# A change to a kernel

A Trainium2 kernel in raw Bass. Each change is traced through the code before it is run; then its result is given, and at the end why.

## The inputs

From the reference program:

~~~python
D_MODEL = 1024
BATCH = 1
SEQ = 2048
DEPTH = 1
D_INNER = 2 * D_MODEL
ATTN_HEADS = 16
ATTN_HEAD_DIM = 64
D_ATTN = ATTN_HEADS * ATTN_HEAD_DIM
DILATED_PATTERNS = ((128, 1), (512, 4), (2048, 16))
ATTN_BLOCK = 128
D_SSM = D_INNER - D_ATTN
SSM_HEAD_DIM = 64
SSM_HEADS = D_SSM // SSM_HEAD_DIM
SSM_GROUPS = 2
D_STATE = 128
CONV_K = 4
CHUNK = 128
D_CONV = D_SSM + 2 * SSM_GROUPS * D_STATE
D_IN_PROJ = 4 * D_ATTN + D_SSM + D_CONV + SSM_HEADS
NORM_EPS = 1e-6
DT_MIN = 1e-3
DT_MAX = 1e-1
kernel_name = 'hymba_dilated_attn_mamba2_hybrid'
_drawn_inputs = setup_inputs
def setup_inputs(seed: int = 0) -> dict:
    key = jax.random.key(seed)
    ks = jax.random.split(key, 12)
    f32 = jnp.float32
    x = jax.random.normal(ks[0], (BATCH, SEQ, D_MODEL), f32)
    norm_pre_w = 1.0 + 0.1 * jax.random.normal(ks[1], (DEPTH, D_MODEL), f32)
    w_in = jax.random.normal(ks[2], (DEPTH, D_MODEL, D_IN_PROJ), f32) * D_MODEL ** -0.5
    conv_w = jax.random.normal(ks[3], (DEPTH, CONV_K, D_CONV), f32) * CONV_K ** -0.5
    conv_b = 0.02 * jax.random.normal(ks[4], (DEPTH, D_CONV), f32)
    dt0 = jnp.exp(jax.random.uniform(ks[5], (DEPTH, SSM_HEADS), f32, math.log(DT_MIN), math.log(DT_MAX)))
    dt_bias = dt0 + jnp.log(-jnp.expm1(-dt0))
    a_log = jnp.log(jax.random.uniform(ks[6], (DEPTH, SSM_HEADS), f32, 1.0, 16.0))
    d_skip = 1.0 + 0.1 * jax.random.normal(ks[7], (DEPTH, SSM_HEADS), f32)
    ssm_norm_w = 1.0 + 0.1 * jax.random.normal(ks[8], (DEPTH, D_SSM), f32)
    w_out = jax.random.normal(ks[9], (DEPTH, D_INNER, D_MODEL), f32) * D_INNER ** -0.5
    norm_post_w = 1.0 + 0.1 * jax.random.normal(ks[10], (DEPTH, D_MODEL), f32)
    return {'x': x, 'norm_pre_w': norm_pre_w, 'w_in': w_in, 'conv_w': conv_w, 'conv_b': conv_b,
            'dt_bias': dt_bias, 'a_log': a_log, 'd_skip': d_skip, 'ssm_norm_w': ssm_norm_w,
            'w_out': w_out, 'norm_post_w': norm_post_w}
def setup_inputs(seed=0):
    import zlib
    import numpy as np
    out = dict(_drawn_inputs(seed))
    spreads = {}
    factors = {'conv_b': 2.979}
    for name, (base, spread) in spreads.items():
        noise = np.random.default_rng([zlib.crc32(name.encode()), seed]).standard_normal(out[name].shape)
        drawn = base * np.exp(spread * noise) if base else spread * noise
        out[name] = __import__('jax').numpy.asarray(drawn.astype(out[name].dtype))
    for name, factor in factors.items():
        out[name] = (out[name] * factor).astype(out[name].dtype)
    return out
~~~

## The kernel

This version passes the check below. Parts that the changes do not touch are left out, as marked.

~~~python
from contextlib import ExitStack
import numpy as np
import concourse.bass as bass
from concourse import mybir
ALU = mybir.AluOpType
ACT = mybir.ActivationFunctionType
F32 = mybir.dt.float32
F32R = mybir.dt.float32r
I32 = mybir.dt.int32
P = 128
SEQ = 2048
D_MODEL = 1024
HEADS = 16
HEAD_DIM = 64
D_ATTN = HEADS * HEAD_DIM
D_SSM = 1024
SSM_HEADS = 16
SSM_GROUPS = 2
HEADS_PER_GROUP = SSM_HEADS // SSM_GROUPS
D_STATE = 128
CONV_K = 4
CHUNK = 128
CHUNKS = SEQ // CHUNK
# ... lines 24 to 29 left out
TT = SEQ // P
# ... lines 31 to 33 left out
V_COL, G_COL, Z_COL = 2 * D_ATTN, 3 * D_ATTN, 4 * D_ATTN
# ... lines 35 to 57 left out
D_X0 = Z_COL + D_SSM
D_B0 = D_X0 + D_SSM
CLASSES = 4
def project(nc, dram, x, norm_pre_w, w_in, conv_w, conv_b):
    with ExitStack() as ctx:
        def sb(name, shape, dt=F32):
            return ctx.enter_context(nc.sbuf_tensor(name, shape, dt))
        def sem(name):
            return ctx.enter_context(nc.semaphore(name))
# ... lines 67 to 75 left out
        tok = sb("tok_tile", [P, TT, P])
        ident = sb("ident", [P, P])
# ... lines 78 to 86 left out
        mm = [ctx.enter_context(nc.psum_tensor(f"mm{i}", [P, BANK], F32)) for i in range(TB)]
        turn = [ctx.enter_context(nc.psum_tensor(f"turn{i}", [P, BANK], F32)) for i in range(4)]
        x_in = [sem(f"x_in{b}") for b in range(2)]
# ... lines 90 to 144 left out
        with nc.Block() as block:
# ... lines 146 to 192 left out
            def _(pool):
# ... lines 194 to 196 left out
                pool.affine_select(out=ident[:, :], in_=ident[:, :], compare_op=ALU.not_equal, fill=1.0,
                                   base=0, pattern=[[-1, P]], channel_multiplier=1).then_inc(consts_made, 1)
# ... lines 199 to 354 left out
            def _(pe):
                def multiply(pair, b, tb):
# ... lines 357 to 361 left out
                    for k in range(KT):
                        pe.matmul(mm[tb][:, :], w_hi[b][:, k, :], u_hi[:, k, block_cols(tb)], start=(k == 0), stop=False)
                        pe.matmul(mm[tb][:, :], w_hi[b][:, k, :], u_lo[:, k, block_cols(tb)], start=False, stop=False)
                        last = pe.matmul(mm[tb][:, :], w_lo[b][:, k, :], u_hi[:, k, block_cols(tb)],
                                         start=False, stop=(k == KT - 1))
                    last.then_inc(product[tb], 1)
                def turn_tile(kind, pair, b):
                    n = turn_index(kind, pair, b)
                    pe.wait_ge(fm_made[b], pair + 1)
                    for q in range(TB):
                        if not (isinstance(n, int) and n == 0):
                            pe.wait_ge(tok_made, (n - 1) * TB + q + 1)
                        for i in range(4):
                            tt = 4 * q + i
                            last = pe.transpose(turn[q][:, i * P:(i + 1) * P], fm[b][:, tt * P:(tt + 1) * P],
# ... lines 377 to 379 left out
                for i in range(TT):
                    pe.wait_ge(normed, i + 1)
                    for h in range(2):
                        if i >= 2:
                            pe.wait_ge(u_lo_made, 2 * (i - 2) + h + 1)
                        for k in range(4):
                            last = pe.transpose(turn[2 * (i % 2) + h][:, k * P:(k + 1) * P],
# ... lines 387 to 397 left out
                pe.transpose(turn[0][:, 0:rows], tap_rows[:, :], ident[0:rows, 0:rows]).then_inc(taps_turned, 1)
# ... lines 399 to 403 left out
                        for k, r, bb in turned_in(kind, pair, previous):
                            if bb == 1 - b:
                                if kind == "v" and isinstance(pair, int):
                                    pe.wait_ge(taps_halved, 1)
                                turn_tile(k, r, bb)
# ... lines 409 to 414 stand in the diff
SPAN = 128
UNITS = CLASSES * CLASS_BLOCKS + TT
# ... lines 417 to 440 stand in the diff
        dist, rem = masked[0][:, :].bitcast(I32), masked[1][:, :].bitcast(I32)
        count, near = masked[2], masked[3]
        cls_out = [sb(f"cls_out{b}", [P, CLASSES, CLASS_BLOCKS, WIDE]) for b in range(2)]
        cls_nat = [sb(f"cls_nat{b}", [P, CLASSES, CLASS_BLOCKS, WIDE]) for b in range(2)]
        nat_out = [sb(f"nat_out{b}", [P, TT, HEAD_DIM]) for b in range(2)]
        nat_min = [sb(f"nat_min{b}", [P, TT]) for b in range(2)]
        nat_sum = [sb(f"nat_sum{b}", [P, TT]) for b in range(2)]
        both_min = sb("both_min", [P, TT])
        drop = sb("drop", [P, 2, TT])
        weight = sb("weight", [P, 2, TT])
        part_sum = sb("part_sum", [P, 2, TT])
        denom = sb("denom", [P, TT])
        inv_denom = sb("inv_denom", [P, TT])
        scale = sb("scale", [P, 2, TT])
# ... lines 455 to 461 stand in the diff
                 for room in (part_a, part_b) for i in range(4)]
        dt_raw, size, expd, one_plus, log1, gap, is_tiny, keep = rooms
        dt, cum = (merged[:, 0:TT // 2, :, :].rearrange("p a b c -> p (a b c)")[:, i * SEG_LEN:(i + 1) * SEG_LEN]
                   for i in range(2))
        by_segment = "h (s j) -> s h j"
        dt_cols = sb("dt_cols", [P, 3])
        ps_s = [ctx.enter_context(nc.psum_tensor(f"ps_s{i}", [P, BANK], F32)) for i in range(S_BANKS)]
        ps_t = [ctx.enter_context(nc.psum_tensor(f"ps_t{i}", [P, BANK], F32)) for i in range(2)]
        ps_o = [ctx.enter_context(nc.psum_tensor(f"ps_o{i}", [P, BANK], F32)) for i in range(2)]
        ps_x = ctx.enter_context(nc.psum_tensor("ps_x", [P, BANK], F32))
        made = sem("made")
        masks_made = sem("masks_made")
        raw_in = {x: sem(f"{x}_in") for x in "qk"}
        high_made = {x: sem(f"{x}_high_made") for x in "qk"}
        split = {x: sem(f"{x}_split") for x in "qk"}
# ... lines 477 to 484 left out
        weighed = sem("weighed")
# ... lines 486 to 493 left out
        stored = sem("stored")
# ... lines 495 to 505 left out
        class Unit:
            def __init__(self, p):
                self.b, self.s = divmod(p, UNITS)
                self.group = self.s // GROUP
                if self.s < CLASS_UNITS:
                    n, c = divmod(self.s, CLASSES)
                    self.blocks = n + 1
                    self.q = q_class[self.b][:, c, n * P:(n + 1) * P]
                    self.k = [k[self.b][:, c * CLASS_LEN:c * CLASS_LEN + self.blocks * P] for k in (k_high, k_rest)]
                    self.mask = class_mask[:, CLASS_LEN - self.blocks * P:]
                    self.v = [v_cls[self.b][:, c * CLASS_BLOCKS + j, :] for j in range(self.blocks)]
                    self.min = cls_out[self.b][:, c, n, HEAD_DIM + 1:HEAD_DIM + 2]
                    self.sum = cls_out[self.b][:, c, n, HEAD_DIM:HEAD_DIM + 1]
                else:
                    n = self.s - CLASS_UNITS
                    first = max(n - 1, 0)
                    self.blocks = n + 1 - first
                    self.q = q_parts[self.b][:, n * P:(n + 1) * P]
                    self.k = [k[self.b][:, :].rearrange("p (c n i) -> p n c i", c=CLASSES, i=SHARE)[:, first:n + 1, :, :]
                              for k in (k_high, k_rest)]
                    self.mask = near_mask[:, :, :, :].rearrange("p n c i -> p (n c i)")[:, 2 * P - self.blocks * P:]
                    self.v = [v_nat[self.b][:, j, :] for j in range(first, n + 1)]
                    self.min = nat_min[self.b][:, n:n + 1]
                    self.sum = nat_sum[self.b][:, n:n + 1]
                self.width = self.blocks * P
        STEPS = 2 * UNITS
# ... lines 532 to 557 left out
        def copy_probs(eng, pair, p, copy):
            u, base = unit[p], pair * STEPS
# ... lines 560 to 593 left out
        with nc.Block() as block:
            @block.sync
            def _(sp):
                feat, tok = dram["feat"], dram["tok"]
# ... lines 598 to 614 left out
                def load_head(head, b, is_last=False):
# ... lines 616 to 629 left out
                    if b == 1:
                        wait(sp, x_read, (head - 1) * (TB // 2) + 1)
                        sp.dma_start(g[:, :], feat[bass.ds((head - 1) * HEAD_DIM + G_COL, P), :]).then_inc(g_in, 16)
                sp.dma_start(dt_raw, dram["dt"].rearrange(by_segment, s=SEGS)).then_inc(dt_in, 16)
                for j, src in enumerate((dt_bias, a_log)):
                    sp.dma_start(dt_cols[:, j:j + 1], src.rearrange("a h -> h a").unsqueeze(0)
                                 .broadcast_to([SEGS, SSM_HEADS, 1]), allow_slow_non_contiguous=True).then_inc(dt_in, 16)
                load_qk(0)
                load_head(0, 0)
                load_head(1, 1)
                for pair in range(1, HEADS // 2 - 1):
                    load_head(pair * 2, 0)
# ... lines 642 to 649 stand in the diff
                    sp.dma_start(dram["attn"][D_ATTN - P:D_ATTN, cols], gated[:, cols]).then_inc(last_out, 16)
# ... lines 651 to 656 stand in the diff
                pool.wait_ge(made, 3)
                pool.affine_select(out=ident[:, :], in_=ident[:, :], compare_op=ALU.not_equal, fill=1.0,
                                   base=0, pattern=[[-1, P]], channel_multiplier=1).then_inc(made, 1)
                pool.affine_select(out=near_mask[:, :, :, :], in_=near_mask[:, :, :, :], compare_op=ALU.is_ge, fill=BIG,
                                   base=SPAN - P, pattern=[[P, 2], [1, CLASSES], [CLASSES, SHARE]],
                                   channel_multiplier=-1).then_inc(made, 1)
                pool.wait_ge(made, 5)
                pool.affine_select(out=near_mask[:, :, :, :], in_=near_mask[:, :, :, :], compare_op=ALU.is_ge, fill=BIG,
                                   base=P, pattern=[[-P, 2], [-1, CLASSES], [-CLASSES, SHARE]],
                                   channel_multiplier=1).then_inc(made, 1)
# ... lines 667 to 672 stand in the diff
                def head_turn(head, b, has_before=True, has_next=True):
                    if has_before:
                        merge(pool, head - 1, 1 - b)
                    if has_next:
                        wait(pool, scored, head * UNITS)
                        if has_before:
                            pool.wait_ge(merge_part, head * 3)
                        for x in "qk":
                            pool.wait_ge(high_made[x], (head + 2) * TB)
                            take_rest(pool, x, 1 - b)
                            if x == "q":
                                pool.wait_ge(split[x], head + 2)
# ... lines 685 to 703 left out
            def _(dve):
# ... lines 705 to 758 left out
                def mask(pair, p):
                    u, base = unit[p], pair * STEPS
# ... lines 761 to 823 left out
                def body(pair):
                    if is_first(pair):
                        mask(pair, 0)
                        mask(pair, 1)
                        mask(pair, 2)
                    for p in range(STEPS):
                        ahead(mask, pair, p, 3)
                        if p % 4 != 2:
# ... lines 832 to 837 stand in the diff
                for n in range(4):
                    gate_read(n, HEADS // 2 - 1, last_banks[n])
            @block.scalar
            def _(act):
                def take_high(x, b, n, head):
                    if n == 0:
                        act.wait_ge(raw_in[x], (head + 1) * 32)
                        wait(act, scored, (head - 1) * UNITS)
# ... lines 846 to 848 left out
                act.activation(dt_cols[:, 2:3], dt_cols[:, 1:2], ACT.Exp).then_inc(dt_exped, 1)
# ... lines 850 to 856 left out
                def exponentiate(pair, p):
                    u, base = unit[p], pair * STEPS
# ... lines 859 to 890 left out
                def body(pair):
                    if is_first(pair):
                        exponentiate(pair, 0)
                    for p in range(STEPS):
                        ahead(exponentiate, pair, p, 1)
                        if p % 4 == 2:
                            copy_probs(act, pair, p, lambda o, i: act.activation(o, i, ACT.Copy))
# ... lines 898 to 904 stand in the diff
                    u, base = unit[p], pair * STEPS
                    if u.s == 0:
                        pe.wait_ge(split["q"], pair * 2 + u.b + 1)
                        pe.wait_ge(split["k"], pair * 2 + u.b + 1)
                        pe.wait_ge(q_sorted, pair * 2 + u.b + 1)
                    wait(pe, masked_made, base + bank_user(p) + 1)
# ... lines 911 to 913 left out
                def turn_probs(pair, p):
                    u, base = unit[p], pair * STEPS
                    pe.wait_ge(exped, base + p + 1)
                    wait(pe, probs_t_made[p % 2], pair * (STEPS // 2) + p // 2)
                    for j in range(u.blocks):
                        last = pe.transpose(ps_t[p % 2][:, j * P:(j + 1) * P], probs[p % RING][:, j * P:(j + 1) * P],
                                            ident[:, :])
                    last.then_inc(probs_turned, 1)
                def weigh(pair, p):
# ... lines 923 to 928 left out
                    for j in range(u.blocks):
                        last = pe.matmul(ps_o[u.group % 2][:, (u.s % GROUP) * HEAD_DIM:(u.s % GROUP + 1) * HEAD_DIM],
# ... lines 931 to 933 left out
                def turn_merged(n, pair, bank=ps_x):
# ... lines 935 to 937 left out
                    for j in range(TT // TB):
                        last = pe.transpose(bank[:, j * P:(j + 1) * P],
                                            merged[:, n * 4 + j, :, :].rearrange("p b f -> p (b f)"), ident[:, :])
                    last.then_inc(gate_turned, 1)
                def turn_dt():
                    pe.wait_ge(cum_made, 1)
                    for j, src in enumerate((cum, dt)):
                        for a in range(2):
                            last = pe.transpose(ps_x[:, (2 * j + a) * P:(2 * j + a + 1) * P],
# ... lines 947 to 962 left out
                        side(pair, p)
                pe.wait_ge(made, 7)
                loop_pairs(body)
                for p in range(STEPS - 2, STEPS):
                    weigh(HEADS // 2 - 1, p)
# ... lines 968 to 974 stand in the diff
        def sem(name):
# ... lines 976 to 1030 stand in the diff
        group = [slice(g * GW, (g + 1) * GW) for g in range(SSM_GROUPS)]
        heads_of = [slice(g * HEADS_PER_GROUP, (g + 1) * HEADS_PER_GROUP) for g in range(SSM_GROUPS)]
        y_flat = y[:, :, :].rearrange("p h d -> p (h d)")
        def spread(ap, n):
            return ap.unsqueeze(2).broadcast_to([P, ap.shape[1], n])
        def cum_of(c):
            return cum_tok[:, c, :]
        with nc.Block() as block:
            @block.sync
            def _(sp):
                def load_w_out(tiles):
                    for t in tiles:
                        sp.dma_start(wo_raw[:, t, :], w_out[t * P:(t + 1) * P, :]).then_inc(wo_in[t], 16)
                def tokens(c):
                    return slice(c * CHUNK, (c + 1) * CHUNK)
                def load_cum(c):
                    wait(sp, "seg_made", c)
                    wait(sp, "small_made", c)
                    sp.dma_start(cum_b[:, :, :].rearrange("p h l -> p (h l)"), dram["cum"][c:c + 1, :]
                                 .broadcast_to([P, SSM_HEADS * CHUNK])).then_inc(S["cum_in"], 16)
                def load_bc(c):
                    wait(sp, "cb_done", c)
                    wait(sp, "off_done", c)
                    sp.dma_start(bc_t[:, :, :], dram["feat"][D_B0:D_B0 + 4 * P, :]
                                 .rearrange("(q n) t -> n q t", n=P)[:, :, tokens(c)]).then_inc(S["bc_in"], 16)
                def load_b(c):
                    wait(sp, "states_done", c)
                    sp.dma_start(b_tok[:, :, :].rearrange("p g n -> p (g n)"), dram["tok"][tokens(c), D_B0:D_B0 + 2 * P])\
                      .then_inc(S["b_in"], 16)
                def load_xs(c):
                    wait(sp, "y_skip", c)
                    sp.dma_start(xs[:, :, :].rearrange("p h d -> p (h d)"), dram["tok"][tokens(c), D_X0:D_X0 + D_SSM])\
                      .then_inc(S["xs_in"], 16)
                def load_z(c):
                    wait(sp, "y_squared", 2 * c)
                    sp.dma_start(z2[:, :], dram["tok"][tokens(c), Z_COL:Z_COL + D_SSM]).then_inc(S["z_in"], 16)
                def load_attn(c):
                    wait(sp, "attn_lo_made", c)
                    sp.dma_start(attn_t[:, :, :], dram["attn"].rearrange("(k p) t -> p k t", p=P)[:, :, tokens(c)])\
                      .then_inc(S["attn_in"], 16)
                def load_residual(c):
                    wait(sp, "out_added", c)
                    sp.dma_start(x_res[:, :], x[tokens(c), :]).then_inc(S["x_in"], 16)
# ... lines 1074 to 1092 stand in the diff
                sp.dma_start(post_w[:, :], norm_post_w.broadcast_to([P, D_MODEL])).then_inc(S["post_in"], 16)
                load_residual(0)
                load_z(1)
                load_cum(2)
                load_bc(2)
                load_xs(2)
                load_b(2)
                load_attn(1)
                for c in range(1, CHUNKS):
                    if c + 1 < CHUNKS:
                        load_z(c + 1)
                    if c + 2 < CHUNKS:
                        load_cum(c + 2)
# ... lines 1106 to 1108 left out
                    if c + 2 < CHUNKS:
                        load_bc(c + 2)
                        load_xs(c + 2)
                        load_b(c + 2)
                    if c + 1 < CHUNKS:
                        load_attn(c + 1)
                store(LAST - 1)
                load_residual(LAST)
                store(LAST)
# ... lines 1118 to 1132 stand in the diff
                    pool.tensor_tensor(x_dt[:, :, :], xs[:, :, :], spread(dt_tok[:, c, :], HEAD_DIM), ALU.mult)\
                        .then_inc(S["x_dt_made"], 1)
                def x_to_end(c):
                    pool.wait_ge(S["grown_made"], c + 1)
                    pool.wait_ge(S["x_dt_made"], c + 1)
                    wait(pool, "states_done", c)
                    pool.tensor_tensor(x_end[:, :, :], x_dt[:, :, :], spread(grown[:, 1, :], HEAD_DIM), ALU.mult)\
                        .then_inc(S["x_end_made"], 1)
                def x_skip(c):
                    if c == 0:
                        pool.wait_ge(S["rows_in"], 32)
                    pool.tensor_tensor(xs[:, :, :], xs[:, :, :], spread(skip[:, :], HEAD_DIM), ALU.mult)\
                        .then_inc(S["skipped"], 1)
# ... lines 1146 to 1155 left out
                    pool.tensor_tensor(rstd[:, 0:2], mean[:, 0:2], minus_half[:, 0:2], ALU.pow).then_inc(S["y_rstd"], 1)
                def attn_low(c):
                    wait(pool, "out_done", 2 * c)
                    pool.wait_ge(S["attn_hi_made"], c + 1)
                    pool.tensor_tensor(mix_lo[:, 0:KA, :], attn_t[:, :, :], mix_hi[:, 0:KA, :].bitcast(F32),
                                       ALU.subtract).then_inc(S["attn_lo_made"], 1)
                def out_root(c):
                    pool.wait_ge(S["out_squared"], 2 * (c + 1))
                    pool.tensor_tensor(mean[:, 2:3], ssq[:, 2:3], ssq[:, 3:4], ALU.add).then_inc(S["out_mean"], 1)
                    pool.wait_ge(S["out_mean"], 2 * c + 1)
                    pool.tensor_scalar(mean[:, 3:4], mean[:, 2:3], 1.0 / D_MODEL, EPS, ALU.mult, ALU.add)\
                        .then_inc(S["out_mean"], 1)
                    pool.wait_ge(S["out_mean"], 2 * c + 2)
                    pool.tensor_tensor(rstd[:, 2:3], mean[:, 3:4], minus_half[:, 2:3], ALU.pow).then_inc(S["out_rstd"], 1)
                def add_residual(c):
# ... lines 1171 to 1176 stand in the diff
                fade(0)
                for c in range(CHUNKS):
                    if c < LAST:
                        x_times_dt(c + 1)
                    y_root(c)
                    if c < LAST:
# ... lines 1183 to 1195 left out
            def _(dve):
# ... lines 1197 to 1206 left out
                def small_exponents(c):
                    dve.wait_ge(S["cum_in"], (c + 1) * 16)
                    wait(dve, "grown_made", c)
                    last = cum_b[:, :, CHUNK - 1:CHUNK].rearrange("p h a -> p (h a)")
                    dve.tensor_copy(small[:, 0, :], last)
                    dve.tensor_tensor(small[:, 1, :], last, cum_of(c), ALU.subtract)
                    dve.tensor_copy(small[:, 2, :], cum_of(c)).then_inc(S["small_made"], 1)
                def segments(c):
                    wait(dve, "diag_done", c)
                    dve.tensor_tensor(decay[:, :, :], cum_b[:, :, :], spread(cum_of(c), CHUNK), ALU.subtract)\
                       .then_inc(S["seg_made"], 1)
                    dve.wait_ge(S["seg_made"], c + 1)
                    dve.tensor_scalar(decay[:, :, :], decay[:, :, :], 0.0, None, ALU.min).then_inc(S["seg_bounded"], 1)
                def weigh(c):
                    dve.wait_ge(S["cb_done"], c + 1)
                    dve.tensor_tensor(cb[:, :, :], ps_cb[:, 0:SSM_GROUPS * CHUNK].rearrange("p (g l) -> p g l", l=CHUNK),
                                      causal[:, :].unsqueeze(1).broadcast_to([P, SSM_GROUPS, CHUNK]), ALU.mult)\
                       .then_inc(S["cb_made"], 1)
# ... lines 1225 to 1231 stand in the diff
                    dve.wait_ge(S["off_done"], c + 1)
                    dve.wait_ge(S["grown_made"], c + 1)
                    wait(dve, "y_turned", c)
                    for g in range(SSM_GROUPS):
                        dve.tensor_tensor(y[:, heads_of[g], :], ps_y[g][:, :].rearrange("p (h d) -> p h d", d=HEAD_DIM),
                                          spread(grown[:, 2, heads_of[g]], HEAD_DIM), ALU.mult).then_inc(S["y_off_made"], 1)
                    dve.wait_ge(S["skipped"], c + 1)
                    dve.wait_ge(S["y_off_made"], 2 * (c + 1))
                    dve.tensor_tensor(y[:, :, :], y[:, :, :], xs[:, :, :], ALU.add).then_inc(S["y_skip"], 1)
                def new_state(c):
                    dve.wait_ge(S["states_done"], c + 1)
                    dve.wait_ge(S["state_faded"], c + 1)
# ... lines 1244 to 1257 left out
                def out_scale(c):
                    if c == 0:
                        dve.wait_ge(S["post_in"], 16)
                    dve.wait_ge(S["out_rstd"], c + 1)
                    for h in range(2):
                        half = slice(h * BANK, (h + 1) * BANK)
                        dve.scalar_tensor_tensor(out=o_tok[:, half], in0=o_tok[:, half], scalar=rstd[:, 2:3],
                                                 in1=post_w[:, half], op0=ALU.mult, op1=ALU.mult)\
                           .then_inc(S["out_scaled"], 1)
                def mix_low(c):
                    for h in range(2):
                        dve.wait_ge(S["mix_hi_made"], 2 * c + h + 1)
# ... lines 1270 to 1278 stand in the diff
                take_low(PORTION[0])
                for c in range(CHUNKS):
                    diag_and_gate(c)
                    if c < LAST:
                        small_exponents(c + 1)
                        segments(c + 1)
# ... lines 1285 to 1300 left out
            def _(act):
# ... lines 1302 to 1308 left out
                def grow(c):
                    act.wait_ge(S["small_made"], c + 1)
                    wait(act, "state_faded", c)
                    act.activation(grown[:, :, :], small[:, :, :], ACT.Exp).then_inc(S["grown_made"], 1)
                def exp_decay(c):
                    act.wait_ge(S["seg_bounded"], c + 1)
                    act.activation(decay[:, :, :], decay[:, :, :], ACT.Exp).then_inc(S["decayed"], 1)
# ... lines 1316 to 1325 left out
                def mix_high(c):
                    act.wait_ge(S["attn_in"], (c + 1) * 16)
                    wait(act, "out_done", c * 2)
                    act.activation(mix_hi[:, 0:KA, :], attn_t[:, :, :], ACT.Copy).then_inc(S["attn_hi_made"], 1)
                    act.wait_ge(S["y_turned"], c + 1)
                    for h in range(2):
                        act.activation(mix_hi[:, KA + 4 * h:KA + 4 * h + 4, :],
                                       ps_turn[h][:, :].rearrange("p (k t) -> p k t", t=P), ACT.Copy)\
                           .then_inc(S["mix_hi_made"], 1)
                def out_read(c, h):
                    act.wait_ge(S["out_done"], 2 * c + h + 1)
                    if h == 0:
                        wait(act, "stored", c * 16)
# ... lines 1339 to 1346 stand in the diff
                    if c < LAST:
                        grow(c + 1)
                    scale_y(c)
                    if c < LAST:
                        exp_decay(c + 1)
# ... lines 1352 to 1364 left out
            def _(pe):
                def project(c, h):
# ... lines 1367 to 1378 left out
                    for kk in range(KO):
# ... lines 1380 to 1383 left out
                        last = pe.matmul(ps_out[h][:, :], mix_lo[:, kk, :], wo_hi[:, kk, cols_h],
                                         start=False, stop=(kk == KO - 1))
                    last.then_inc(S["out_done"], 1)
                def mix_b_and_c(c):
                    pe.wait_ge(S["bc_in"], (c + 1) * 16)
                    wait(pe, "state_made", c)
                    for g in range(SSM_GROUPS):
                        last = pe.matmul(ps_cb[:, g * CHUNK:(g + 1) * CHUNK], bc_t[:, g, :], bc_t[:, SSM_GROUPS + g, :],
                                         start=True, stop=True)
                    last.then_inc(S["cb_done"], 1)
                def read_state(c):
                    wait(pe, "state_made", c)
                    wait(pe, "y_diag_made", c)
                    for g in range(SSM_GROUPS):
                        last = pe.matmul(ps_y[g][:, :], bc_t[:, SSM_GROUPS + g, :],
                                         state[:, heads_of[g], :].rearrange("p h d -> p (h d)"), start=True, stop=True)
                    last.then_inc(S["off_done"], 1)
                def chunk_states(c):
# ... lines 1402 to 1404 left out
                    for g in range(SSM_GROUPS):
                        last = pe.matmul(ps_state[g][:, :], b_tok[:, g, :],
                                         x_end[:, heads_of[g], :].rearrange("p h d -> p (h d)"), start=True, stop=True)
                    last.then_inc(S["states_done"], 1)
                def diagonal(c):
# ... lines 1410 to 1412 left out
                    for h in range(SSM_HEADS):
                        at = (h % HEADS_PER_GROUP) * HEAD_DIM
                        last = pe.matmul(ps_y[h // HEADS_PER_GROUP][:, at:at + HEAD_DIM], decay[:, h, :], x_dt[:, h, :],
                                         start=True, stop=True)
                    last.then_inc(S["diag_done"], 1)
                def turn(c):
                    pe.wait_ge(S["y_scaled"], 2 * (c + 1))
                    wait(pe, "mix_lo_made", 2 * c)
                    for kk in range(KA):
                        last = pe.transpose(ps_turn[kk // 4][:, (kk % 4) * P:(kk % 4 + 1) * P],
# ... lines 1423 to 1442 left out
def hybrid_layer_kernel(nc, x, norm_pre_w, w_in, conv_w, conv_b, dt_bias, a_log, d_skip, ssm_norm_w, w_out,
                        norm_post_w, out):
    def scratch(name, shape):
        return nc.dram_tensor(name, shape, F32, kind="Internal").ap()
    dram = {
        "feat": scratch("feat", (FT * P, SEQ)),
        "tok": scratch("tok", (SEQ, FT * P)),
        "dt": scratch("dt_scratch", (SSM_HEADS, SEQ)),
        "cum": scratch("cum_scratch", (CHUNKS, SSM_HEADS * CHUNK)),
# ... lines 1452 to 1461 stand in the diff
    import numpy as _np
    import concourse.bacc as _bacc
    from concourse import mybir as _mybir
    from concourse.bass_utils import run_bass_kernel_spmd as _run
    nc = _bacc.Bacc("TRN2", target_bir_lowering=False, num_devices=1)
    arrays, args = {}, []
    for name in _INS:
        a = _np.ascontiguousarray(inputs[name])
        arrays[f"in_{name}_dram"] = a
        args.append(nc.dram_tensor(f"in_{name}_dram", a.shape, _mybir.dt.from_np(a.dtype), kind="ExternalInput").ap())
    args.append(nc.dram_tensor("out_dram", (1, SEQ, D_MODEL), F32, kind="ExternalOutput").ap())
# ... lines 1473 to 1475 left out
~~~

## The check

Each version is built for the chip and then run in the instruction-level simulator with its race detector on. The run must end, and the outputs must be finite and agree with the reference within bounds. A version can fail by a data race, a semaphore race, a deadlock, NaN or inf, wrong values, a read of memory that it has not written, or a refusal by the build. The simulator fills memory that was never written with NaN and refuses most reads of bytes that still belong to an earlier tile. The race detector takes semaphore waits and drains, with what follows from them, as order. Queue order serves between TensorE's matmuls and transposes, except in the row-tile case below; on another engine it does not order a compute instruction's write after an earlier compute instruction's read, whatever the distance. It also counts as data races, when nothing orders them, two engines on one PSUM bank and 32-partition quadrant, reads included; two matmuls from different row tiles of one tiling mode into one bank and quadrant; and two Pool instructions in which different Q7 cores both read or both write the same 16 partitions, the cores being counted from each operand's start partition. A wait on an engine's compute instruction covers its earlier compute instructions. Most reads of SBUF or PSUM bytes last written under another tensor's name are refused, padding included.

## Change 1, to the kernel above

~~~diff
--- before.py
+++ after.py
@@ -409,6 +409,9 @@
                 segment_steps(pe, step)
                 for tb in range(TB):
                     multiply(PAIRS, 0, tb)
+KO = 2 * D_MODEL // P
+KA = D_ATTN // P
+WO_AHEAD = 12
 CLASS_LEN = SEQ // CLASSES
 CLASS_BLOCKS = CLASS_LEN // P
 SHARE = P // CLASSES
@@ -417,24 +420,57 @@
 CLASS_UNITS = CLASSES * CLASS_BLOCKS
 GROUP = 8
 WIDE = HEAD_DIM + 2
-def attend(nc, dram, dt_bias, a_log, cum_tok, dt_tok):
+class EarlyScan:
+    def __init__(self, nc, ctx):
+        def sb(name, shape, dt=F32):
+            return ctx.enter_context(nc.sbuf_tensor(name, shape, dt))
+        self.cum_tok = sb("cum_tok", [P, CHUNKS, SSM_HEADS])
+        self.dt_tok = sb("dt_tok", [P, CHUNKS, SSM_HEADS])
+        self.ident = sb("ident_c", [P, P])
+        self.causal = sb("causal", [P, P])
+        self.minus_half = sb("minus_half", [P, 4])
+        self.skip = sb("skip", [P, SSM_HEADS])
+        self.norm_w = sb("norm_w", [P, KA])
+        self.cum_b = sb("cum_b", [P, SSM_HEADS, CHUNK])
+        self.xs = sb("xs", [P, SSM_HEADS, HEAD_DIM])
+        self.b_tok = sb("b_tok", [P, SSM_GROUPS, D_STATE])
+        self.bc_t = sb("bc_t", [P, 2 * SSM_GROUPS, CHUNK])
+        self.state = sb("state", [P, SSM_HEADS, HEAD_DIM])
+        self.small = sb("small", [P, 3, SSM_HEADS])
+        self.grown = sb("grown", [P, 3, SSM_HEADS])
+        names = ("made rows_in post_in wo_hi_made wo_lo_made xs_in z_in b_in bc_in cum_in attn_in x_in "
+                 "small_made grown_made seg_made seg_bounded decayed cb_done cb_made weighed_made x_dt_made "
+                 "x_end_made skipped states_done off_done y_off_made state_faded state_made y_skip diag_done "
+                 "y_diag_made y_gated y_squared mean_made y_rstd y_scaled y_turned mix_hi_made mix_lo_made "
+                 "attn_hi_made attn_lo_made out_done out_squared out_mean out_rstd out_scaled out_added stored").split()
+        self.sems = {n: ctx.enter_context(nc.semaphore("c_" + n)) for n in names}
+        self.wo_in = [ctx.enter_context(nc.semaphore(f"c_wo_in{t}")) for t in range(KO)]
+        with nc.sbuf_tensor("wo_raw", [P, KO, D_MODEL], F32) as self.wo_raw, \
+             nc.sbuf_tensor("seg", [P, SSM_HEADS, CHUNK], F32) as self.seg:
+            pass
+def attend(nc, dram, dt_bias, a_log, early, w_out, d_skip, ssm_norm_w):
     with ExitStack() as ctx:
         def sb(name, shape, dt=F32):
             return ctx.enter_context(nc.sbuf_tensor(name, shape, dt))
         def sem(name):
             return ctx.enter_context(nc.semaphore(name))
         S_BANKS, RING = 3, 4
+        cum_tok, dt_tok, S = early.cum_tok, early.dt_tok, early.sems
+        raw = {x: sb(f"raw_{x}", [P, SEQ]) for x in "qk"}
+        q_parts, q_class, k_high, k_rest, v_nat, v_cls = [], [], [], [], [], []
+        for b in range(2):
+            q_parts.append(sb(f"q_parts{b}", [P, SEQ], F32R))
+            q_class.append(sb(f"q_class{b}", [P, CLASSES, CLASS_LEN], F32R))
+            k_high.append(sb(f"k_high{b}", [P, SEQ], F32R))
+            k_rest.append(sb(f"k_rest{b}", [P, SEQ], F32R))
+            if b == 0:
+                g = sb("g", [P, SEQ])
+                gated = sb("gated", [P, SEQ])
+            v_nat.append(sb(f"v_nat{b}", [P, TT, HEAD_DIM]))
+            v_cls.append(sb(f"v_cls{b}", [P, CLASS_UNITS, HEAD_DIM]))
         ident = sb("ident_b", [P, P])
         near_mask = sb("near_mask", [P, 2, CLASSES, SHARE])
         class_mask = sb("class_mask", [P, CLASS_LEN])
-        raw = {x: sb(f"raw_{x}", [P, SEQ]) for x in "qk"}
-        q_parts = [sb(f"q_parts{b}", [P, SEQ], F32R) for b in range(2)]
-        q_class = [sb(f"q_class{b}", [P, CLASSES, CLASS_LEN], F32R) for b in range(2)]
-        k_high = [sb(f"k_high{b}", [P, SEQ], F32R) for b in range(2)]
-        k_rest = [sb(f"k_rest{b}", [P, SEQ], F32R) for b in range(2)]
-        g = sb("g", [P, SEQ])
-        v_nat = [sb(f"v_nat{b}", [P, TT, HEAD_DIM]) for b in range(2)]
-        v_cls = [sb(f"v_cls{b}", [P, CLASS_UNITS, HEAD_DIM]) for b in range(2)]
         masked = [sb(f"masked{r}", [P, BANK]) for r in range(RING)]
         probs = [sb(f"probs{r}", [P, BANK]) for r in range(RING)]
         probs_t = [sb(f"probs_t{r}", [P, BANK]) for r in range(RING)]
@@ -455,7 +491,6 @@
         part_a = sb("part_a", [P, TT, HEAD_DIM])
         part_b = sb("part_b", [P, TT, HEAD_DIM])
         merged = sb("merged", [P, TT, 2, HEAD_DIM])
-        gated = sb("gated", [P, SEQ])
         SEGS = P // SSM_HEADS
         SEG_LEN = SEQ // SEGS
         rooms = [room[:, :, :].rearrange("p a b -> p (a b)")[:, i * SEG_LEN:(i + 1) * SEG_LEN]
@@ -642,8 +677,26 @@
                     load_head(pair * 2 + 1, 1)
                 load_head(HEADS - 2, 0)
                 load_head(HEADS - 1, 1, is_last=True)
+                def load_w_out(tiles):
+                    for t in tiles:
+                        sp.dma_start(early.wo_raw[:, t, :], w_out[t * P:(t + 1) * P, :]).then_inc(early.wo_in[t], 16)
+                first = slice(0, CHUNK)
+                sp.dma_start(early.cum_b[:, :, :].rearrange("p h l -> p (h l)"), dram["cum"][0:1, :]
+                             .broadcast_to([P, SSM_HEADS * CHUNK])).then_inc(S["cum_in"], 16)
                 sp.wait_ge(split["k"], HEADS)
+                sp.wait_ge(weighed, (HEADS - 1) * UNITS)
+                load_w_out(range(0, WO_AHEAD // 2))
                 relayout(HEADS - 1, 1)
+                sp.dma_start(early.bc_t[:, :, :], dram["feat"][D_B0:D_B0 + 4 * P, :]
+                             .rearrange("(q n) t -> n q t", n=P)[:, :, first]).then_inc(S["bc_in"], 16)
+                sp.dma_start(early.b_tok[:, :, :].rearrange("p g n -> p (g n)"), tok[first, D_B0:D_B0 + 2 * P])\
+                  .then_inc(S["b_in"], 16)
+                sp.dma_start(early.xs[:, :, :].rearrange("p h d -> p (h d)"), tok[first, D_X0:D_X0 + D_SSM])\
+                  .then_inc(S["xs_in"], 16)
+                sp.dma_start(early.skip[:, :], d_skip.broadcast_to([P, SSM_HEADS])).then_inc(S["rows_in"], 16)
+                sp.dma_start(early.norm_w[:, :], ssm_norm_w.rearrange("a (n p) -> p (a n)", p=P),
+                             allow_slow_non_contiguous=True).then_inc(S["rows_in"], 16)
+                load_w_out(range(WO_AHEAD // 2, WO_AHEAD))
                 for n in range(TB):
                     sp.wait_ge(x_read, (HEADS // 2 - 1) * TB + n + 2)
                     cols = slice(n * BANK, (n + 1) * BANK)
@@ -651,6 +704,10 @@
                 sp.wait_ge(last_out, 16 * TB)
             @block.gpsimd
             def _(pool):
+                pool.memset(early.ident[:, :], 0.0).then_inc(S["made"], 1)
+                pool.memset(early.causal[:, :], 1.0).then_inc(S["made"], 1)
+                pool.memset(early.minus_half[:, :], -0.5).then_inc(S["made"], 1)
+                pool.memset(early.state[:, :, :], 0.0).then_inc(S["made"], 1)
                 pool.memset(ident[:, :], 0.0).then_inc(made, 1)
                 pool.memset(near_mask[:, :, :, :], 0.0).then_inc(made, 1)
                 pool.iota(dist, pattern=[[-1, CLASS_LEN]], base=CLASS_LEN - P, channel_multiplier=1).then_inc(made, 1)
@@ -667,6 +724,12 @@
                 pool.wait_ge(masks_made, 7)
                 pool.affine_select(out=class_mask[:, :], in_=class_mask[:, :], compare_op=ALU.is_ge, fill=BIG,
                                    base=CLASS_LEN - P, pattern=[[-1, CLASS_LEN]], channel_multiplier=1).then_inc(made, 1)
+                pool.wait_ge(S["made"], 4)
+                pool.affine_select(out=early.ident[:, :], in_=early.ident[:, :], compare_op=ALU.not_equal, fill=1.0,
+                                   base=0, pattern=[[-1, P]], channel_multiplier=1).then_inc(S["made"], 1)
+                pool.affine_select(out=early.causal[:, :], in_=early.causal[:, :], compare_op=ALU.is_ge, fill=0.0,
+                                   base=0, pattern=[[1, P]], channel_multiplier=-1).then_inc(S["made"], 1)
+                pool.wait_ge(S["made"], 6)
                 def store(pair):
                     pool.wait_ge(x_read, (pair + 1) * TB + 1)
                     pool.dma_start(dram["attn"][bass.ds(pair * P, P), :], gated[:, :]).then_inc(stored, 16)
@@ -832,6 +895,17 @@
                             copy_most(pair, p)
                         side(pair, p)
                 loop_pairs(body)
+                dve.wait_ge(S["cum_in"], 16)
+                last = early.cum_b[:, :, CHUNK - 1:CHUNK].rearrange("p h a -> p (h a)")
+                dve.tensor_copy(early.small[:, 0, :], last)
+                dve.tensor_tensor(early.small[:, 1, :], last, cum_tok[:, 0, :], ALU.subtract)
+                dve.tensor_copy(early.small[:, 2, :], cum_tok[:, 0, :]).then_inc(S["small_made"], 1)
+                dve.wait_ge(weighed, (HEADS - 1) * UNITS)
+                dve.tensor_tensor(early.seg[:, :, :], early.cum_b[:, :, :],
+                                  cum_tok[:, 0, :].unsqueeze(2).broadcast_to([P, SSM_HEADS, CHUNK]), ALU.subtract)\
+                   .then_inc(S["seg_made"], 1)
+                dve.wait_ge(S["seg_made"], 1)
+                dve.tensor_scalar(early.seg[:, :, :], early.seg[:, :, :], 0.0, None, ALU.min).then_inc(S["seg_bounded"], 1)
                 merge_drops(HEADS - 1, 1)
                 merge_scales(HEADS - 1, 1)
                 merge(dve, HEADS - 1, 1)
@@ -898,7 +972,11 @@
                         side(pair, p)
                 loop_pairs(body)
                 group_read(HEADS // 2 - 1, STEPS - 1)
+                act.wait_ge(S["small_made"], 1)
+                act.activation(early.grown[:, :, :], early.small[:, :, :], ACT.Exp).then_inc(S["grown_made"], 1)
                 weights(HEADS - 1)
+                act.wait_ge(S["seg_bounded"], 1)
+                act.activation(early.seg[:, :, :], early.seg[:, :, :], ACT.Exp).then_inc(S["decayed"], 1)
             @block.tensor
             def _(pe):
                 def score(pair, p):
@@ -968,7 +1046,7 @@
                 pe.wait_ge(masked_made, HEADS * UNITS)
                 for n in range(TB):
                     turn_merged(n, HEADS // 2 - 1, last_banks[n])
-def scan_and_project(nc, dram, cum_tok, dt_tok, x, w_out, d_skip, ssm_norm_w, norm_post_w, out):
+def scan_and_project(nc, dram, early, x, w_out, norm_post_w, out):
     with ExitStack() as ctx:
         def sb(name, shape, dt=F32):
             return ctx.enter_context(nc.sbuf_tensor(name, shape, dt))
@@ -976,55 +1054,36 @@
             return ctx.enter_context(nc.semaphore(name))
         def ps(name):
             return ctx.enter_context(nc.psum_tensor(name, [P, BANK], F32))
-        KO = 2 * D_MODEL // P
-        KA = D_ATTN // P
         HD = SSM_HEADS * HEAD_DIM
         GW = HEADS_PER_GROUP * HEAD_DIM
         LAST = CHUNKS - 1
-        ident = sb("ident_c", [P, P])
-        causal = sb("causal", [P, P])
+        cum_tok, dt_tok, S, wo_in, wo_raw = early.cum_tok, early.dt_tok, early.sems, early.wo_in, early.wo_raw
+        ident, causal, minus_half, skip, norm_w = early.ident, early.causal, early.minus_half, early.skip, early.norm_w
+        cum_b, xs, b_tok, bc_t, state = early.cum_b, early.xs, early.b_tok, early.bc_t, early.state
+        small, grown = early.small, early.grown
+        wo_lo = sb("wo_lo", [P, KO, D_MODEL], F32R)
+        decay = sb("decay", [P, SSM_HEADS, CHUNK])
         wo_hi = sb("wo_hi", [P, KO, D_MODEL], F32R)
-        with nc.sbuf_tensor("wo_raw", [P, KO, D_MODEL], F32) as wo_raw:
-            pass
-        wo_lo = sb("wo_lo", [P, KO, D_MODEL], F32R)
         mix_hi = sb("mix_hi", [P, KO, P], F32R)
         mix_lo = sb("mix_lo", [P, KO, P], F32R)
         post_w = sb("post_w", [P, D_MODEL])
-        norm_w = sb("norm_w", [P, KA])
-        skip = sb("skip", [P, SSM_HEADS])
-        cum_b = sb("cum_b", [P, SSM_HEADS, CHUNK])
-        decay = sb("decay", [P, SSM_HEADS, CHUNK])
-        xs = sb("xs", [P, SSM_HEADS, HEAD_DIM])
         x_dt = sb("x_dt", [P, SSM_HEADS, HEAD_DIM])
         x_end = sb("x_end", [P, SSM_HEADS, HEAD_DIM])
         y = sb("y", [P, SSM_HEADS, HEAD_DIM])
         z2 = sb("z2", [P, HD])
-        b_tok = sb("b_tok", [P, SSM_GROUPS, D_STATE])
-        bc_t = sb("bc_t", [P, 2 * SSM_GROUPS, CHUNK])
-        state = sb("state", [P, SSM_HEADS, HEAD_DIM])
         attn_t = sb("attn_t", [P, KA, P])
         x_res = sb("x_res", [P, D_MODEL])
         o_tok = sb("o_tok", [P, D_MODEL])
         cb = sb("cb", [P, SSM_GROUPS, CHUNK])
-        small = sb("small", [P, 3, SSM_HEADS])
-        grown = sb("grown", [P, 3, SSM_HEADS])
         ssq = sb("ssq", [P, 4])
         mean = sb("mean", [P, 4])
         rstd = sb("rstd", [P, 4])
-        minus_half = sb("minus_half", [P, 4])
         PORTION = [range(i * KO // 4, (i + 1) * KO // 4) for i in range(4)]
         ps_state = [ps("ps_state0"), ps("ps_state1")]
         ps_cb = ps_state[0]
         ps_turn = [ps("ps_turn0"), ps("ps_turn1")]
         ps_y = [ps("ps_y0"), ps("ps_y1")]
         ps_out = [ps("ps_out0"), ps("ps_out1")]
-        names = ("made rows_in post_in wo_hi_made wo_lo_made xs_in z_in b_in bc_in cum_in attn_in x_in "
-                 "small_made grown_made seg_made seg_bounded decayed cb_done cb_made weighed_made x_dt_made "
-                 "x_end_made skipped states_done off_done y_off_made state_faded state_made y_skip diag_done "
-                 "y_diag_made y_gated y_squared mean_made y_rstd y_scaled y_turned mix_hi_made mix_lo_made "
-                 "attn_hi_made attn_lo_made out_done out_squared out_mean out_rstd out_scaled out_added stored").split()
-        S = {n: sem("c_" + n) for n in names}
-        wo_in = [sem(f"c_wo_in{t}") for t in range(KO)]
         def wait(eng, name, value):
             if value > 0:
                 eng.wait_ge(S[name], value)
@@ -1074,19 +1133,10 @@
                 def store(c):
                     sp.wait_ge(S["out_added"], c + 1)
                     sp.dma_start(out[tokens(c), :], o_tok[:, :]).then_inc(S["stored"], 16)
-                load_cum(0)
-                load_bc(0)
-                load_b(0)
-                load_xs(0)
-                load_w_out(range(0, 2))
-                sp.dma_start(skip[:, :], d_skip.broadcast_to([P, SSM_HEADS])).then_inc(S["rows_in"], 16)
-                sp.dma_start(norm_w[:, :], ssm_norm_w.rearrange("a (n p) -> p (a n)", p=P),
-                             allow_slow_non_contiguous=True).then_inc(S["rows_in"], 16)
                 load_z(0)
+                load_cum(1)
                 load_attn(0)
-                load_w_out(range(2, 8))
-                load_cum(1)
-                load_w_out(range(8, KO))
+                load_w_out(range(WO_AHEAD, KO))
                 load_bc(1)
                 load_b(1)
                 load_xs(1)
@@ -1118,15 +1168,6 @@
                 sp.wait_ge(S["stored"], 16 * CHUNKS)
             @block.gpsimd
             def _(pool):
-                pool.memset(ident[:, :], 0.0).then_inc(S["made"], 1)
-                pool.memset(causal[:, :], 1.0).then_inc(S["made"], 1)
-                pool.memset(minus_half[:, :], -0.5).then_inc(S["made"], 1)
-                pool.memset(state[:, :, :], 0.0).then_inc(S["made"], 1)
-                pool.wait_ge(S["made"], 4)
-                pool.affine_select(out=ident[:, :], in_=ident[:, :], compare_op=ALU.not_equal, fill=1.0,
-                                   base=0, pattern=[[-1, P]], channel_multiplier=1).then_inc(S["made"], 1)
-                pool.affine_select(out=causal[:, :], in_=causal[:, :], compare_op=ALU.is_ge, fill=0.0,
-                                   base=0, pattern=[[1, P]], channel_multiplier=-1).then_inc(S["made"], 1)
                 def x_times_dt(c):
                     pool.wait_ge(S["xs_in"], (c + 1) * 16)
                     wait(pool, "diag_done", c)
@@ -1171,6 +1212,7 @@
                     pool.wait_ge(S["out_scaled"], 2 * (c + 1))
                     pool.wait_ge(S["x_in"], 16 * (c + 1))
                     pool.tensor_tensor(o_tok[:, :], o_tok[:, :], x_res[:, :], ALU.add).then_inc(S["out_added"], 1)
+                pool.wait_ge(S["made"], 6)
                 x_times_dt(0)
                 x_to_end(0)
                 x_skip(0)
@@ -1225,7 +1267,8 @@
                     dve.wait_ge(S["decayed"], c + 1)
                     dve.wait_ge(S["cb_made"], c + 1)
                     for g in range(SSM_GROUPS):
-                        dve.tensor_tensor(decay[:, heads_of[g], :], decay[:, heads_of[g], :],
+                        exps = early.seg if c == 0 else decay
+                        dve.tensor_tensor(decay[:, heads_of[g], :], exps[:, heads_of[g], :],
                                           cb[:, g, :].unsqueeze(1).broadcast_to([P, HEADS_PER_GROUP, CHUNK]),
                                           ALU.mult).then_inc(S["weighed_made"], 1)
                 def off_and_skip(c):
@@ -1270,9 +1313,6 @@
                         at = slice(KA + 4 * h, KA + 4 * h + 4)
                         dve.tensor_tensor(mix_lo[:, at, :], ps_turn[h][:, :].rearrange("p (k t) -> p k t", t=P),
                                           mix_hi[:, at, :].bitcast(F32), ALU.subtract).then_inc(S["mix_lo_made"], 1)
-                dve.wait_ge(S["made"], 6)
-                small_exponents(0)
-                segments(0)
                 weigh(0)
                 off_and_skip(0)
                 new_state(0)
@@ -1339,8 +1379,6 @@
                     act.activation(o_tok[:, h * BANK:(h + 1) * BANK], ps_out[h][:, :], ACT.Copy)
                     act.activation(ps_out[h][:, :], ps_out[h][:, :], ACT.Square,
                                    accum_out=ssq[:, 2 + h:3 + h]).then_inc(S["out_squared"], 1)
-                grow(0)
-                exp_decay(0)
                 take_high(PORTION[0])
                 for c in range(CHUNKS):
                     square_y(c)
@@ -1452,10 +1490,10 @@
         "attn": scratch("attn", (D_ATTN, SEQ)),
     }
     project(nc, dram, x[0], norm_pre_w, w_in[0], conv_w[0], conv_b)
-    with nc.sbuf_tensor("cum_tok", [P, CHUNKS, SSM_HEADS], F32) as cum_tok, \
-         nc.sbuf_tensor("dt_tok", [P, CHUNKS, SSM_HEADS], F32) as dt_tok:
-        attend(nc, dram, dt_bias, a_log, cum_tok, dt_tok)
-        scan_and_project(nc, dram, cum_tok, dt_tok, x[0], w_out[0], d_skip, ssm_norm_w, norm_post_w, out[0])
+    with ExitStack() as ctx:
+        early = EarlyScan(nc, ctx)
+        attend(nc, dram, dt_bias, a_log, early, w_out[0], d_skip, ssm_norm_w)
+        scan_and_project(nc, dram, early, x[0], w_out[0], norm_post_w, out[0])
 _INS = ["x", "norm_pre_w", "w_in", "conv_w", "conv_b", "dt_bias", "a_log", "d_skip", "ssm_norm_w", "w_out",
         "norm_post_w"]
 def kernel(**inputs):
~~~

### Trace

1. The diff, in order.
 - Module constants KO=16, KA=8, WO_AHEAD=12.
 - `EarlyScan`: 14 live SBUF tensors, 48 named semaphores plus 16 `wo_in`, and `wo_raw` and `seg`, allocated and released at once.
 - `attend`: allocation reordered; `gated` moved beside `g`.
 - Sync queue: first-chunk loads of `cum_b`, `bc_t`, `b_tok`, `xs`, `skip`, `norm_w` and w_out tiles 0-11, with a new wait on `weighed`.
 - Pool: four memsets and two selects moved into `attend`.
 - Vector: `small` and `seg` for chunk 0. Scalar: `grown` and the exponential of `seg`.
 - `scan_and_project`: names taken from `early`, `wo_lo` and `decay` allocated first, chunk-0 work removed, `weigh(0)` reads `early.seg`.
 - Caller: one ExitStack.

2. Overlay map, offsets from the end of `grown`. `wo_raw` is 16 x 1024 x 4 = 64 KiB at 0-64; `seg` is 16 x 128 x 4 = 8 KiB at 64-72. In `attend`: raw_q 0-8, raw_k 8-16, q_parts0 16-24, q_class0 24-32, k_high0 32-40, k_rest0 40-48, g 48-56, gated 56-64, v_nat0 64-68, v_cls0 68-72, then the b=1 buffers. One w_out tile is 4 KiB, so tiles 0-5 cover raw_q, raw_k and q_parts0; tiles 6-11 cover q_class0, k_high0 and k_rest0. Tiles 12-15 would hit g and gated, and they stay in the later block. `seg` covers exactly v_nat0 and v_cls0.

3. Are raw_q and raw_k dead when tile 0 is loaded? The queue has `sp.wait_ge(split["k"], HEADS)`. In Pool's `head_turn(14, 0)` the waits reach `high_made[x]` = 16*TB, then `take_rest(pool, x, 1 - b)` handles q, then k, and the q branch waits `split` = 16. The sixteenth k split therefore follows the last q split on Pool, and both follow ACT's high parts. The bodies are left out, but the counts match head 15 being the last user. A wait on an engine's compute instruction covers its earlier compute instructions, so the raw reads are ordered.

4. Are the b=0 buffers dead? `sp.wait_ge(weighed, (HEADS - 1) * UNITS)` is 15 x 32 = 480. Heads 0-14 have been weighed at 480 if `weighed` rises once per unit; its increment line is left out. The neighbours `scored` and `exped` count per unit (`head * UNITS`, `base + p + 1`), which fits. Head 14 has b=0 and head 15 has b=1. Scores of head 14 precede its weighing on TensorE, so q_parts0, q_class0, k_high0 and k_rest0 have been read. Pool's sort and ACT's writes come before those scores by the `split` and `q_sorted` waits. v_nat0 and v_cls0 are also last read by head 14's weighing, and Vector waits for 480 itself before writing `seg`. Nothing printed reloads a b=0 buffer after `load_head(HEADS - 2, 0)`.

5. Can the new waits form a cycle? Sync now waits for 480 before `relayout(HEADS - 1, 1)`. Weighing head 14 comes before anything that needs head 15's relayout, whose results serve only the final merge. Vector waits `cum_in` 16 after its loop; Sync issues that load before its own two waits. Scalar finishes its loop and `group_read` before waiting `small_made`; then `weights(HEADS - 1)` needs Vector's merge drops, which Vector reaches after its seg work without needing anything that Scalar does after its `small_made` wait. Scalar's last wait, `seg_bounded`, was met before those drops. No cycle.

6. Is DRAM `cum` written before the early `cum_b` load? The store and its semaphore are left out. The `cum` room lies in `merged`, so head 0's merge must follow the completed store of those bytes. Sync waits `x_read` (head-1)*2+1 in `load_head` for odd heads; at head 15 that is 29, which follows gates that read turned merged data. That chain orders the load. `feat` and `tok` were produced by the previous block and are only read here.

7. Vector's and Scalar's early work. Three writes fill `small`, the last incrementing `small_made`; a wait covers the earlier two. The subtract into `seg` increments `seg_made`, Vector waits 1 before the in-place min, and Scalar waits `seg_bounded` before the in-place Exp. `cum_tok` was filled in the dt phase, long before the loop's end. All operands are SBUF fp32 from partition 0.

8. Pool setup. Memsets bring `made` to 4, which is waited, the selects bring it to 6, and `pool.wait_ge(S["made"], 6)` finishes them inside `attend`. Was the removed `dve.wait_ge(S["made"], 6)` needed in the scan? `causal`, `ident` and `state` are complete before Pool leaves the first block, and the other engines enter the next block after it. Closed.

9. The scan's overlay. `wo_lo` now lies at 0-64, over `wo_raw` as in the old trick; `decay` at 64-72, exactly over `seg`; `wo_hi` at 72-136. At c=0, g=0 reads seg heads 0-7 and writes decay heads 0-7, the same bytes element for element. g=1 then reads seg heads 8-15, still last written as `seg`. Name ownership holds. For c=1, `segments(1)` writes `decay` after `diag_done` 1, and `exps` selects `decay`.

10. Semaphore totals. `load_cum(1)` waits `seg_made` 1 and `small_made` 1, both now given in `attend`, and brings `cum_in` to 32, which `small_exponents(1)` waits for. The removed `grow(0)` and `exp_decay(0)` are replaced by `grown_made` 1 and `decayed` 1. `rows_in` still reaches 32 from two loads and is waited at 32. `xs_in`, `bc_in` and `b_in` reach 16 once and 32 with load(1). Each `wo_in[t]` gets one 16: tiles 0-5, 6-11, and `range(WO_AHEAD, KO)` = 12-15. Loads may still be in flight at the block's end, but their scan users wait on these semaphores.

11. Space in `attend`. Early tensors: 1024+1024+512+512+16+64+32+8192+4096+1024+2048+4096+192+192 = 23024 bytes. Attend: raw 16384, q and k 65536, g and gated 16384, v 16384, sum 114688; ident and masks 3584; masked, probs and probs_t 24576; cls_out and cls_nat 4 x 4224 = 16896; nat_out 8192; nat_min and nat_sum 256; the small statistics 704; part_a, part_b and merged 16384; dt_cols 12. Total 185292, with early 208316. The Trainium skill's SBUF page gives about 208 KiB usable. About 4.4 KiB is left, more than padding could take.

12. Space in the scan. wo_lo, decay and wo_hi 139264; mix 16384; post_w 4096; x_dt, x_end, y and z2 16384; attn_t, x_res and o_tok 12288; cb 1024; statistics 48; sum 189488. With early it is 212512, about 300 bytes under. The old scan had the same live set with `cum_tok` and `dt_tok`, so only the order changes. Semaphores grow by 64 in `attend`, against the 256 on the core by the Trainium skill's overview, of which some are reserved; the listed attend semaphores are a few dozen.

13. Weighing. The riskiest new access is the w_out load and the `seg` write over head 14's live buffers, closed by the wait on `weighed` at 480 together with `split["k"]` at 16. What remains is hidden: the unit of `weighed` and the completion chain of the `cum` store. The printed counts fit both. No fault was found; the forecast is that the version passes.

Verdict before the run: it passes the check (chance of passing: 83 in 100).

### Result

The version passed the check. It also gave the right result on a Trainium2 chip.

## Why change 1 passed

A near version read memory that it had not written, or went out of bounds:

~~~text
RuntimeError: Attempt to read data for sbuf tensor decay (id: 92) accessed memory that's potentially conflicting with
  - seg (line 449, 
~~~

From that version to this one:

~~~diff
--- before.py
+++ after.py
@@ -1268,5 +1268,6 @@
                     dve.wait_ge(S["cb_made"], c + 1)
                     for g in range(SSM_GROUPS):
-                        dve.tensor_tensor(decay[:, heads_of[g], :], decay[:, heads_of[g], :],
+                        exps = early.seg if c == 0 else decay
+                        dve.tensor_tensor(decay[:, heads_of[g], :], exps[:, heads_of[g], :],
                                           cb[:, g, :].unsqueeze(1).broadcast_to([P, HEADS_PER_GROUP, CHUNK]),
                                           ALU.mult).then_inc(S["weighed_made"], 1)
~~~

The easiest place to break is the handover of chunk 0's exponentials. `early.seg` is written in `attend` by Vector and, last, by `act.activation(early.seg[:, :, :], early.seg[:, :, :], ACT.Exp)`. `decay`, allocated right after `wo_lo`, covers the same 8192 bytes per partition under another name. The check refuses most reads of bytes last written under another tensor's name.

The line `exps = early.seg if c == 0 else decay` keeps this right. Trip g=0 reads heads 0-7 as `seg` and writes those bytes as `decay`; trip g=1 reads heads 8-15, still last written as `seg`. From chunk 1, `segments(c)` writes `decay` first. `dve.wait_ge(S["decayed"], c + 1)` orders the read after the exponential.

The near version read `decay[:, heads_of[g], :]` at chunk 0, and its message names exactly `decay` conflicting with `seg`. On a chip that read would take the same bytes, so likely harmless there (not run).

The early writes over live attention buffers are held by `sp.wait_ge(weighed, (HEADS - 1) * UNITS)`, `sp.wait_ge(split["k"], HEADS)` and Vector's own wait for 15 x 32 = 480. No near version tests these.

The trace in hindsight. The forecast was right. Step 9 decided it: it places `decay` "exactly over `seg`", follows both trips of the group loop and closes the read by name. Recounted: 48 names, 23024 early bytes, 208316 in `attend`, and 212512 in the scan, about 300 under the usable size of about 212,800.

Steps 3, 4, 6 and 7 lean on left-out lines: the split bodies, the increment of `weighed`, the store of `cum`, and the filling of `cum_tok`. Step 8 assumes order between blocks. The pass settles these for the checker's run. Step 13 names the `weighed` overlay as the riskiest access, whereas the near version failed at the read that step 9 closes.

To carry over. When work moves to an earlier phase and its result is handed over through overlaid SBUF bytes, check that the first read uses the name that last wrote them, for each trip of an in-place loop.
